# A change to a kernel

A Trainium2 kernel in raw Bass. Each change is traced through the code before it is run; then its result is given, and at the end why.

## The inputs

From the reference program:

~~~python
D_MODEL = 1024
BATCH = 1
SEQ = 256
DEPTH = 1
EPS = 1e-6
ROPE_THETA = 10000.0
Q_BLOCK = 128
A_HEADS = 8
A_HEAD_DIM = 64
A_WIDTH = A_HEADS * A_HEAD_DIM
MOBA_BLOCK = 256
MOBA_TOPK = 3
B_HEADS = 8
B_NOPE = 64
B_ROPE = 32
B_QK = B_NOPE + B_ROPE
B_V = 64
B_Q_RANK = 384
B_KV_RANK = 256
B_WIDTH = B_HEADS * B_V
D_FF = 4 * D_MODEL
IN_SPLITS = (A_WIDTH, A_WIDTH, A_WIDTH, B_Q_RANK, B_KV_RANK, B_ROPE, D_MODEL, D_MODEL)
IN_WIDTH = sum(IN_SPLITS)
kernel_name = "hybrid_gated_moba_mla_block"
_drawn_inputs = setup_inputs
def setup_inputs(seed: int = 0) -> dict:
    key = jax.random.key(seed)
    ks = jax.random.split(key, 15)
    def dense(k, fan_in, shape):
        return jax.random.normal(k, shape, jnp.float32) * fan_in ** -0.5
    def gain(k, shape):
        return 1.0 + 0.02 * jax.random.normal(k, shape, jnp.float32)
    return {
        "x": jax.random.normal(ks[0], (BATCH, SEQ, D_MODEL), jnp.float32),
        "g_mix": gain(ks[1], (DEPTH, D_MODEL)),
        "w_in": dense(ks[2], D_MODEL, (DEPTH, D_MODEL, IN_WIDTH)),
        "b_gate": 0.02 * jax.random.normal(ks[3], (DEPTH, 2, D_MODEL), jnp.float32),
        "g_cq": gain(ks[4], (DEPTH, B_Q_RANK)),
        "w_q_up": dense(ks[5], B_Q_RANK, (DEPTH, B_Q_RANK, B_HEADS * B_QK)),
        "g_ckv": gain(ks[6], (DEPTH, B_KV_RANK)),
        "w_kv_up": dense(ks[7], B_KV_RANK, (DEPTH, B_KV_RANK, B_HEADS * (B_NOPE + B_V))),
        "w_o_a": dense(ks[8], A_WIDTH, (DEPTH, A_WIDTH, D_MODEL)),
        "w_o_b": dense(ks[9], B_WIDTH, (DEPTH, B_WIDTH, D_MODEL)),
        "w_out": dense(ks[10], D_MODEL, (DEPTH, D_MODEL, D_MODEL)),
        "g_mlp": gain(ks[11], (DEPTH, D_MODEL)),
        "w_ff1": dense(ks[12], D_MODEL, (DEPTH, D_MODEL, D_FF)),
        "w_ff2": dense(ks[13], D_FF, (DEPTH, D_FF, D_MODEL)),
        "g_final": gain(ks[14], (D_MODEL,)),
    }
def setup_inputs(seed=0):
    import zlib
    import numpy as np
    out = dict(_drawn_inputs(seed))
    spreads = {}
    factors = {'g_mix': 8.0, 'b_gate': 8.0, 'g_cq': 8.0, 'g_ckv': 8.0, 'g_mlp': 9.054, 'g_final': 8.278}
    for name, (base, spread) in spreads.items():
        noise = np.random.default_rng([zlib.crc32(name.encode()), seed]).standard_normal(out[name].shape)
        drawn = base * np.exp(spread * noise) if base else spread * noise
        out[name] = jnp.asarray(drawn.astype(out[name].dtype))
    for name, factor in factors.items():
        out[name] = (out[name] * factor).astype(out[name].dtype)
    return out
~~~

## The kernel

This version passes the check below. Parts that the changes do not touch are left out, as marked.

~~~python
from contextlib import ExitStack
import numpy as np
import concourse.bass as bass
from concourse import mybir
F32 = mybir.dt.float32
F32R = mybir.dt.float32r
BF16 = mybir.dt.bfloat16
ALU = mybir.AluOpType
ACT = mybir.ActivationFunctionType
AX_X = mybir.AxisListType.X
P = 128
SEQ, D = 256, 1024
TT = SEQ // P
KT = D // P
A_HEADS, A_DIM = 8, 64
A_WIDTH = A_HEADS * A_DIM
B_HEADS, B_NOPE, B_ROPE, B_V = 8, 64, 32, 64
B_QK = B_NOPE + B_ROPE
Q_RANK, KV_RANK = 384, 256
D_FF = 4 * D
EPS = 1e-6
# ... lines 22 to 25 left out
ROOT_D = float(D) ** 0.5
QUART = 256
HALF = 512
# ... lines 29 to 34 left out
NGATE = 2 * D // HALF
# ... lines 36 to 39 left out
SLOTS = 4
SLOT_W = 2048
# ... lines 42 to 61 left out
S_BANK = 4
# ... lines 63 to 65 left out
QK_BANK = (7, 4, 5, 6)
# ... lines 67 to 70 left out
X_PARTS = ((0, 0, KT), (1, 0, 4), (1, 4, KT))
# ... lines 72 to 74 left out
X_BANK = {(0, 0): 4, (0, 1): 5, (0, 2): 2, (0, 3): 3, (1, 0): 4, (1, 1): 5, (1, 2): 3, (1, 3): 3}
X_COL = {(1, 3): P}
BOTH_BANK = {4: 6, 5: 7, 6: 2, 7: 2}
BOTH_READY = {4: 1, 5: 2, 6: 4, 7: 4}
ROW_BANK = (2, 3, 0, 1)
U_BANK = 4
# ... lines 81 to 94 left out
def hybrid_block(nc, x, g_mix, w_in, b_gate, g_cq, w_q_up, g_ckv, w_kv_up, w_o_a, w_o_b, w_out,
# ... lines 96 to 104 left out
    with ExitStack() as ctx:
        def sb(name, shape, dt):
            return ctx.enter_context(nc.sbuf_tensor(name, shape, dt))
        def sem(name):
            return ctx.enter_context(nc.semaphore(name))
        raw = sb("raw", [P, SLOTS, SLOT_W], F32)
        whi = sb("whi", [P, SLOTS, SLOT_W], F32R)
        wlo = sb("wlo", [P, SLOTS, SLOT_W], F32R)
        xs = sb("xs", [P, TT, D], F32)
# ... lines 114 to 119 left out
        prob = sb("prob", [P, 4, HALF], F32)
# ... lines 121 to 132 left out
        ssq = sb("ssq", [P, 15], F32)
        var = sb("var", [P, 12], F32)
# ... lines 135 to 138 left out
        with ExitStack() as mixer:
            gates = mixer.enter_context(nc.sbuf_tensor("gates", [P, TT, 2 * D], F32))
            v_a = mixer.enter_context(nc.sbuf_tensor("v_a", [P, TT, A_WIDTH], F32))
            v_b = mixer.enter_context(nc.sbuf_tensor("v_b", [P, TT, B_HEADS * B_V], F32))
            qkT_a = mixer.enter_context(nc.sbuf_tensor("qkT_a", [P, 2, 4, SEQ], F32))
        t3_raw = sb("t3_raw", [P, 2, HALF], F32)
        t24_raw = sb("t24_raw", [P, 2, HALF], F32)
        t_hi = sb("t_hi", [P, 2, 3 * HALF], F32R)
        t_lo = sb("t_lo", [P, 2, 3 * HALF], F32R)
        ps = ctx.enter_context(nc.psum_tensor("ps", [P, 8, HALF], F32))
        N_MIX, N_CQ, N_CKV, N_MLP, N_FIN = 0, 2, 4, 6, 8
        R_QA, R_QB = 10, 12
        SSQ_MLP, SSQ_FIN = 6, 10
        cq_rows = gates[:, 1, 0:TT * Q_RANK].rearrange("p (t n) -> p t n", t=TT)
        ckv_rows = gates[:, 1, TT * Q_RANK:TT * (Q_RANK + KV_RANK)].rearrange("p (t n) -> p t n", t=TT)
        g_mlp_row = qkT_b[:, 1, 0:4, :].rearrange("p a b -> p (a b)")
        g_fin_row = qkT_b[:, 1, 4:8, :].rearrange("p a b -> p (a b)")
        oT_hi = lat_hi[:, :, :].rearrange("p (path k) s -> p path k s", path=2)
        oT_lo = lat_lo[:, :, :].rearrange("p (path k) s -> p path k s", path=2)
        t3_hi, t3_lo = ([t[:, p, 0:HALF] for p in range(2)] for t in (t_hi, t_lo))
        t24_hi, t24_lo = ([t[:, p, HALF:3 * HALF] for p in range(2)] for t in (t_hi, t_lo))
# ... lines 160 to 165 stand in the diff
        gmix_landed = sem("gmix_landed")
        glat_landed = sem("glat_landed")
        gains_turned = sem("gains_turned")
        gcol_ready = sem("gcol_ready")
        warm_ready = sem("warm_ready")
        tab_landed = sem("tab_landed")
        bias_landed = sem("bias_landed")
        grow_landed = sem("grow_landed")
        k_landed = [sem(f"k_landed{k}") for k in range(3)]
        k_high = [sem(f"k_high{k}") for k in range(2)]
        k_low = sem("k_low")
        even_high = sem("even_high")
        even_low = sem("even_low")
        first_landed = sem("first_landed")
        raw_landed = [sem(f"raw_landed{s}") for s in range(SLOTS)]
        out_stored = sem("out_stored")
        zeroed = sem("zeroed")
        const_ready = sem("const_ready")
# ... lines 184 to 192 left out
        ssq_done = sem("ssq_done")
# ... lines 194 to 237 left out
        uT_lo_done = sem("uT_lo_done")
        ff_done = sem("ff_done")
        w1_hi = sem("w1_hi")
        w1_lo = sem("w1_lo")
        w2_hi = sem("w2_hi")
        w2_lo = sem("w2_lo")
        last_hi = sem("last_hi")
        last_lo = sem("last_lo")
        t3_landed = [sem(f"t3_landed{p}") for p in range(2)]
        t1_summed = [sem(f"t1_summed{p}") for p in range(2)]
        t3_summed = [sem(f"t3_summed{p}") for p in range(2)]
        t_part = sem("t_part")
        t24_ready = sem("t24_ready")
        s_part = sem("s_part")
        left_hi = sem("left_hi")
        left_lo = sem("left_lo")
        rows0_done = sem("rows0_done")
        rows0_read = sem("rows0_read")
# ... lines 256 to 267 stand in the diff
        fin_rows = sem("fin_rows")
        fin_rows_act = sem("fin_rows_act")
        out_stored_act = sem("out_stored_act")
        ACT_READ = {CQ: (lat_rows, 2), CKV: (lat_rows, 4), VA: (act_read, 2), QB0: (rows_act, 2),
                    QB1: (rows_act, 4), KVB0: (rows_act, 6), KVB1: (rows_act, 8)}
        DVE_READ = {CKV: (krope_done, 2), KA: (rows_dve, 2), QA: (rows_dve, 4), QB0: (rows_dve, 6),
                    QB1: (rows_dve, 8)}
        DVE_READ.update({GATE0 + q: (gate_lin, TT * (q + 1)) for q in range(NGATE)})
        def used(u):
            for c in range(CHUNKS):
                first, n, _ = UNITS_OF[c]
                if first <= u < first + n:
                    if u < first + n - 1:
                        return chunk_half, 1 + sum(UNITS_OF[b][1] == 2 for b in range(c))
                    return chunk_done, TT * (c + 1)
            if u < U_OUT:
                return y_done, 4 + u - U_WO + 1
            if u < U_FF:
                return mix_done, 3 + (u - U_OUT) // 2
# ... lines 287 to 313 left out
        def _(sp):
            def load_unit(u):
                s, src = u % SLOTS, unit_source(u)
                dst = raw[:, s, 0:unit_width(u)].rearrange("p (k n) -> p k n", k=src.shape[1])
                if u >= SLOTS:
                    sp.wait_ge(wlo_ready, 2 * (u - SLOTS) + 2)
                sp.dma_start(dst, src).then_inc(raw_landed[s], 16)
            def load_first(u, k0, k1, landed):
                src = unit_source(u)
                dst = raw[:, u, 0:unit_width(u)].rearrange("p (k n) -> p k n", k=src.shape[1])
                sp.dma_start(dst[:, k0:k1, :], src[:, k0:k1, :]).then_inc(landed, 16)
            def load_x(i):
                t, cols = X_PARTS[i][0], slice(X_PARTS[i][1] * P, X_PARTS[i][2] * P)
                sp.dma_start(xs[:, t, cols], x_v[:, t, cols]).then_inc(x_landed[i], 16)
            def ff_slot(j):
                return raw[:, (U_FF + j) % SLOTS, :]
            def load_w1(c, p):
# ... lines 331 to 334 left out
                cols = c * HALF + p * 256
                sp.dma_start(ff_slot(p).rearrange("p (k n) -> p k n", k=KT),
                             w1_v[:, :, cols:cols + 256]).then_inc(raw_landed[(U_FF + p) % SLOTS], 16)
# ... lines 338 to 340 left out
            def load_w2(c, p):
                if c == 1:
                    sp.wait_ge(wlo_ready, 2 * (U_FF + 2 + p) + 2)
                elif c > 1:
# ... lines 345 to 347 left out
                if 1 <= c < FAST:
                    sp.dma_start(t3_raw[:, p, :], w2_rows(c, p)[:, 0, HALF:D]).then_inc(t3_landed[p], 16)
# ... lines 350 to 376 left out
            for n in range(2):
                sp.wait_ge(fin_rows_act, n + 1)
                sp.dma_start(out_v[:, 0, n * HALF:(n + 1) * HALF],
                             final_rows[:, 0, n * HALF:(n + 1) * HALF]).then_inc(out_stored, 16)
            for n in range(2):
                cols = slice(HALF + n * QUART, HALF + (n + 1) * QUART)
                sp.wait_ge(fin_rows, n + 1)
                sp.dma_start(out_v[:, 1, cols], final_rows[:, 1, cols]).then_inc(out_stored, 16)
# ... lines 385 to 387 left out
        def _(pool):
# ... lines 389 to 405 left out
            def inverse_root(src, dst, w, width, rest=EPS):
                pool.tensor_scalar(var[:, dst:dst + w], src, 1.0 / width, rest, ALU.mult,
                                   ALU.add).then_inc(var_done, 1)
                n_var[0] += 1
                pool.wait_ge(var_done, n_var[0])
                pool.tensor_tensor(rstd[:, dst:dst + w], var[:, dst:dst + w], neg_half[:, 0:w],
# ... lines 412 to 414 left out
            def scaled(src, dst, factor):
                pool.tensor_scalar(rstd[:, dst:dst + TT], rstd[:, src:src + TT], factor, None,
                                   ALU.mult).then_inc(rstd_done, 1)
                n_rstd[0] += 1
            pool.wait_ge(ssq_done, 2)
            inverse_root(ssq[:, N_MIX:N_MIX + TT], N_MIX, TT, D)
            scaled(N_MIX, R_QA, SCALE_A)
            pool.wait_ge(ssq_done, 4)
            inverse_root(ssq[:, N_CQ:N_CQ + TT], N_CQ, TT, Q_RANK)
            scaled(N_CQ, R_QB, SCALE_B)
            pool.wait_ge(ssq_done, 6)
            inverse_root(ssq[:, N_CKV:N_CKV + TT], N_CKV, TT, KV_RANK)
# ... lines 427 to 432 left out
            pool.dma_start(g_fin_row, g_final.partition_broadcast(P)).then_inc(grow_landed, 16)
            def sum_blocks(c, p):
# ... lines 435 to 437 left out
                pool.dma_start(raw[:, s, HALF:2 * HALF], rows_of[:, 0, 0:HALF], accum_op=ALU.add)\
                    .then_inc(t1_summed[p], 16)
                pool.wait_ge(t3_landed[p], 16 * c)
                pool.dma_start(t3_raw[:, p, :], rows_of[:, 1, HALF:D], accum_op=ALU.add)\
                    .then_inc(t3_summed[p], 16)
            for t in range(TT):
                first = ssq[:, SSQ_MLP + 2 * t:SSQ_MLP + 2 * t + 1]
                pool.wait_ge(ssq_done, 6 + 2 * t + 1)
                pool.tensor_scalar(var[:, 10:11], first, 1.0 / D, EPS, ALU.mult, ALU.add).then_inc(var_done, 1)
                n_var[0] += 1
                pool.wait_ge(var_done, n_var[0])
                pool.wait_ge(ssq_done, 6 + 2 * t + 2)
                inverse_root(ssq[:, SSQ_MLP + 2 * t + 1:SSQ_MLP + 2 * t + 2], N_MLP + t, 1, D, var[:, 10:11])
            for c in range(1, FAST):
                for p in range(2):
                    sum_blocks(c, p)
            pool.wait_ge(grow_landed, 32)
            pool.tensor_scalar(g_fin_row, g_fin_row, ROOT_D, None, ALU.mult).then_inc(gfin_ready, 1)
            pool.wait_ge(gfin_ready, 1)
# ... lines 457 to 467 stand in the diff
            pool.tensor_tensor(rstd[:, N_FIN + 1:N_FIN + 2], var[:, N_FIN + 1:N_FIN + 2], neg_half[:, 0:1],
                               ALU.pow).then_inc(fin_rstd, 1)
        RSTD_MIX, RSTD_QA, RSTD_CQ, RSTD_QB, RSTD_CKV, RSTD_MLP, RSTD_FIN = 1, 2, 3, 4, 5, 6, 8
        @block.scalar
        def _(act):
            def copy(dst, src, scale=1.0):
                return nc.scalar.activation(dst, src, ACT.Copy, scale=scale)
            def high(u, h):
                s, w = u % SLOTS, unit_width(u) // 2
                if h == 0:
                    act.wait_ge(raw_landed[s], 16 * (u // SLOTS + 1))
                    if u >= SLOTS:
                        act.wait_ge(*used(u - SLOTS))
                copy(whi[:, s, h * w:(h + 1) * w], raw[:, s, h * w:(h + 1) * w]).then_inc(whi_ready, 1)
            def high_unit(u):
                high(u, 0)
                high(u, 1)
            def squares(src, n, col, junk):
                nc.scalar.activation(junk, src, ACT.Square, accum_out=ssq[:, col:col + 1]).then_inc(ssq_done, 1)
# ... lines 487 to 489 left out
            def qkT_copy(e):
                act.wait_ge(qk_turned, e + 1)
                bank = QK_BANK[e % 4]
                src = ps[:, bank, :].rearrange("p (b s) -> p b s", b=4)
                if e < 4:
                    which, t = 1 - e // 2, e % 2
                    copy(qkT_a[:, which, :, t * P:(t + 1) * P], src).then_inc(qkT_ready, 1)
                elif e < 8:
                    c, t = (e - 4) // 2, e % 2
                    copy(qkT_b[0:B_QK, 0, 4 * c:4 * c + 4, t * P:(t + 1) * P],
                         src[0:B_QK, :, :]).then_inc(qkT_ready, 1)
                else:
                    c, t = (e - 8) // 2, e % 2
                    for odd in range(2):
                        m = copy(qkT_b[0:B_NOPE, 1, 4 * c + odd:4 * c + 4:2, t * P:(t + 1) * P],
                                 src[odd * B_NOPE:(odd + 1) * B_NOPE, 0:2, :])
                    m.then_inc(qkT_ready, 1)
            def up_rows(c, t):
                src = chunk(c, t).rearrange("p (h n) -> p h n", h=4)
                slot = 2 * ((c - QB0) % 2) + t
                dst = rows[:, slot, 0:4 * B_QK].rearrange("p (h n) -> p h n", h=4)[:, :, 0:B_NOPE]
                if c >= KVB0:
                    dst = rows[:, slot, 0:4 * B_NOPE].rearrange("p (h n) -> p h n", h=4)
# ... lines 513 to 516 left out
                    copy(v_b[:, t, h * B_V:(h + 4) * B_V].rearrange("p (h n) -> p h n", h=4),
                         src[:, :, B_NOPE:B_NOPE + B_V], r)
# ... lines 519 to 522 left out
                copy(dst, src[:, :, 0:B_NOPE], r).then_inc(rows_act, 1)
# ... lines 524 to 541 left out
            def first_high(k):
                w = slice(k * Q_RANK, (k + 1) * Q_RANK)
# ... lines 544 to 551 left out
            def second_high(k):
                w = slice((k - 4) * Q_RANK, (k - 3) * Q_RANK)
# ... lines 554 to 565 left out
            for t in range(TT):
                high_unit(2 + t)
                squares(xs[:, t, :], D, N_MIX + t, rows[:, 2 * t:2 * t + 2, :].rearrange("p a b -> p (a b)"))
# ... lines 569 to 573 left out
            for t in range(TT):
                squares(cq_rows[:, t, :], Q_RANK, N_CQ + t, prob[:, 2 + t, 0:Q_RANK])
# ... lines 576 to 581 left out
            for t in range(TT):
                squares(ckv_rows[:, t, :], KV_RANK, N_CKV + t, prob[:, 2 + t, 0:KV_RANK])
# ... lines 584 to 619 left out
            def exps(g):
# ... lines 621 to 625 left out
                for i, h in enumerate(heads):
                    cols = slice(i * keys, (i + 1) * keys)
                    e = nc.scalar.activation(prob[:, g % 2, cols], ps[:, S_BANK + g % 2, cols], ACT.Exp,
                                             bias=negmax[:, g, i:i + 1],
                                             accum_out=rowsum[:, 2 * path + t, h:h + 1])
# ... lines 631 to 642 left out
            def pT_copy(g):
# ... lines 644 to 646 left out
                copy(prob[:, 2 + g % 2, :], ps[:, T_BANK[g % 2], :]).then_inc(pT_ready, 1)
# ... lines 648 to 682 left out
            def res_squares(i, done, col):
                act.wait_ge(done, i + 1)
                t, n = divmod(i, 2)
                squares(xs[:, t, n * HALF:(n + 1) * HALF], HALF, col + i, prob[:, i, :])
            res_squares(0, res_done, SSQ_MLP)
            res_squares(1, res_done, SSQ_MLP)
# ... lines 689 to 693 left out
            res_squares(2, res_done, SSQ_MLP)
            high(31, 1)
            res_squares(3, res_done, SSQ_MLP)
# ... lines 697 to 699 left out
            def relu(c, p):
                act.wait_ge(u_done, c * 2 + p + 1)
                nc.scalar.activation(prob[:, p, :], ps[:, 4 + p, :], ACT.Relu).then_inc(u_act, 1)
# ... lines 703 to 728 left out
            def relu_square(c, p):
                act.wait_ge(u_done, c * 2 + p + 1)
                nc.scalar.activation(prob[:, p, :], ps[:, U_BANK, :], ACT.Relu).then_inc(u_act, 1)
                act.wait_ge(u_act, c * 2 + p + 1)
                nc.scalar.activation(rows[:, 2 * p + 1, :], prob[:, p, :], ACT.Square).then_inc(u_sq, 1)
# ... lines 734 to 777 left out
            mlp_chunk(1, first=True)
            with act.Fori(2, FAST - 1) as c:
                mlp_chunk(c)
            mlp_chunk(FAST - 1, last=True)
            u_high(0)
            act.wait_ge(w2_used, 2 * FAST)
            copy(p1_copy, ps[:, P1, :]).then_inc(p1_read, 1)
            high_last(1)
            relu_square(FAST, 1)
            u_high(1)
            def final_act(t, n):
                if t == 0:
                    act.wait_ge(fin_gain, n + 1)
                else:
                    act.wait_ge(fin_scaled, 1)
                act.wait_ge(fin_rstd, t + 1)
                cols = slice(n * HALF, (n + 1) * HALF)
                copy(final_rows[:, t, cols], final_rows[:, t, cols],
                     rstd[:, N_FIN + t:N_FIN + t + 1]).then_inc(fin_rows_act, 1)
# ... lines 797 to 812 stand in the diff
            act.dma_start(out_v[:, 1, 0:HALF], final_rows[:, 1, 0:HALF]).then_inc(out_stored_act, 16)
        @block.vector
        def _(dve):
            def low(u, h):
                s, w = u % SLOTS, unit_width(u) // 2
                dve.wait_ge(whi_ready, 2 * u + h + 1)
                nc.vector.tensor_tensor(wlo[:, s, h * w:(h + 1) * w], raw[:, s, h * w:(h + 1) * w],
                                        whi[:, s, h * w:(h + 1) * w].bitcast(F32),
                                        ALU.subtract).then_inc(wlo_ready, 1)
            def low_unit(u):
                low(u, 0)
                low(u, 1)
            def chunk(c, t):
                dve.wait_ge(chunk_done, TT * c + t + 1)
                return ps[:, 2 * (c % 2) + t, 0:SHAPE[c][0]]
            n_rot = [0]
            def rotate(src, dst, tab, t, r, heads, dim, tmp_a, tmp_b, done, before):
                if before:
                    dve.wait_ge(done, before)
# ... lines 832 to 836 left out
                nc.vector.scalar_tensor_tensor(out=a, in0=src, scalar=r, in1=cos, op0=ALU.mult, op1=ALU.mult)
                nc.vector.scalar_tensor_tensor(out=b[:, :, 0:half], in0=src[:, :, half:dim], scalar=r,
                                               in1=sin[:, :, 0:half], op0=ALU.mult, op1=ALU.mult)
                nc.vector.scalar_tensor_tensor(out=b[:, :, half:dim], in0=src[:, :, 0:half], scalar=r,
                                               in1=sin[:, :, half:dim], op0=ALU.mult,
                                               op1=ALU.mult).then_inc(rope_part, 1)
                n_rot[0] += 1
                dve.wait_ge(rope_part, n_rot[0])
                nc.vector.tensor_tensor(dst, a, b, ALU.add).then_inc(done, 1)
            def rotate_a(c):
                for t in range(TT):
                    src = chunk(c, t).rearrange("p (h n) -> p h n", h=A_HEADS)
                    col = (N_MIX if c == KA else R_QA) + t
                    slot = 2 * (c - KA) + t
                    rotate(src, rows[:, slot, :].rearrange("p (h n) -> p h n", h=A_HEADS), tab_a, t,
                           rstd[:, col:col + 1], A_HEADS, A_DIM, prob[:, 0, :],
                           prob[:, 1, :], rows_dve, slot)
            def rotate_qb(c):
                for t in range(TT):
                    src = chunk(c, t).rearrange("p (h n) -> p h n", h=4)[:, :, B_NOPE:B_QK]
                    slot = 2 * (c - QB0) + t
                    dve.wait_ge(rows_act, slot + 1)
                    dst = rows[:, slot, 0:4 * B_QK].rearrange("p (h n) -> p h n", h=4)[:, :, B_NOPE:B_QK]
                    rotate(src, dst, tab_b, t, rstd[:, R_QB + t:R_QB + t + 1], 4, B_ROPE,
                           prob[:, 0, 0:4 * B_ROPE], prob[:, 1, 0:4 * B_ROPE], rows_dve, 4 + slot)
            nc.vector.memset(warm[:, :], 0.0).then_inc(warm_ready, 1)
            def split_low(k, rows_of, src, hi_done):
                dve.wait_ge(xT_hi_done, hi_done)
                nc.vector.scalar_tensor_tensor(out=xT_lo[:, k, rows_of], in0=src, scalar=gcol[:, k:k + 1],
                                               in1=xT_hi[:, k, rows_of].bitcast(F32),
                                               op0=ALU.mult, op1=ALU.subtract).then_inc(xT_lo_done, 1)
            def x_low(t, k):
                col = X_COL.get((t, k), 0)
                split_low(k, slice(t * P, (t + 1) * P), ps[:, X_BANK[t, k], col:col + P],
                          TURNED.index((t, 3 if t and k == 2 else k)) + 1)
            def x_low_both(k):
                split_low(k, slice(0, SEQ), ps[:, BOTH_BANK[k], k % 2 * SEQ:(k % 2 + 1) * SEQ],
                          len(TURNED) + BOTH_READY[k])
            def first_low(k):
                w = slice(k * Q_RANK, (k + 1) * Q_RANK)
                dve.wait_ge(*(k_high[k], 1) if k < 2 else (whi_ready, k - 1))
                nc.vector.tensor_tensor(wlo[:, 0, w], raw[:, 0, w], whi[:, 0, w].bitcast(F32),
# ... lines 879 to 889 left out
            for k in range(4, KT):
                x_low_both(k)
                w = slice((k - 4) * Q_RANK, (k - 3) * Q_RANK)
                dve.wait_ge(*(even_high, k // 2 - 1) if k % 2 == 0 else (whi_ready, k // 2 + 1))
                nc.vector.tensor_tensor(wlo[:, 1, w], raw[:, 1, w], whi[:, 1, w].bitcast(F32),
# ... lines 895 to 906 left out
            for k in range(5):
                dve.wait_ge(latT_hi, min(k // 2 * 2 + 2, 5))
                nc.vector.scalar_tensor_tensor(out=lat_lo[:, k, :],
# ... lines 910 to 912 left out
                                               op0=ALU.mult, op1=ALU.subtract).then_inc(latT_lo, 1)
# ... lines 914 to 929 left out
            def row_max(g):
                path, t, heads = GROUPS[g]
                keys, n = P * (t + 1), len(heads)
                src = ps[:, S_BANK + g % 2, :].rearrange("p (h k) -> p h k", h=n)
                diag = src[:, :, t * P:keys]
                dve.wait_ge(scored, g // 2 + 1)
                nc.vector.tensor_tensor(diag, diag, bcast(causal[:, :], n), ALU.add).then_inc(masked, 1)
                dve.wait_ge(masked, g + 1)
                nc.vector.tensor_reduce(negmax[:, g, 0:n], src, AX_X, ALU.max, negate=True).then_inc(max_ready, 1)
            def p_scale(g):
                path, t, heads = GROUPS[g]
                keys, n = P * (t + 1), len(heads)
                of = slice(heads[0], heads[-1] + 1, 2)
# ... lines 943 to 946 left out
                p = prob[:, g % 2, :].rearrange("p (h k) -> p h k", h=n)
                nc.vector.tensor_tensor(p, p, r.unsqueeze(2).broadcast_to([P, n, keys]),
                                        ALU.mult).then_inc(p_scaled, 1)
# ... lines 950 to 956 left out
            def gate_rows(q):
                for t in range(TT):
                    g = gates[:, t, q * HALF:(q + 1) * HALF]
                    nc.vector.scalar_tensor_tensor(out=g, in0=chunk(GATE0 + q, t),
                                                   scalar=rstd[:, N_MIX + t:N_MIX + t + 1], in1=g,
                                                   op0=ALU.mult, op1=ALU.add).then_inc(gate_lin, 1)
# ... lines 963 to 980 left out
            def gated(i):
# ... lines 982 to 984 left out
                for path in range(2):
# ... lines 986 to 988 left out
                    m = nc.vector.scalar_tensor_tensor(out=prob[:, path, :],
                                                       in0=gates[:, t, q * HALF:(q + 1) * HALF],
                                                       scalar=1.0, in1=ps[:, Y_BANK[i] + path, :],
                                                       op0=ALU.add, op1=ALU.mult)
                m.then_inc(m_part, 1)
                dve.wait_ge(m_part, i + 1)
                nc.vector.tensor_tensor(rows[:, i, :], prob[:, 0, :], prob[:, 1, :], ALU.add)\
                    .then_inc(m_rows, 1)
            def turned_low(j, hi_done, ready, t, half, scale):
                dve.wait_ge(hi_done, j + 1)
                nc.vector.scalar_tensor_tensor(out=xT_lo[:, 4 * half:4 * half + 4, t * P:(t + 1) * P],
# ... lines 1000 to 1002 left out
                                               op0=ALU.mult, op1=ALU.subtract).then_inc(ready, 1)
# ... lines 1004 to 1016 left out
            def residual(i, done, ready):
                t, n = divmod(i, 2)
                dve.wait_ge(done, i + 1)
                xr = xs[:, t, n * HALF:(n + 1) * HALF]
                nc.vector.tensor_tensor(xr, ps[:, ROW_BANK[i], :], xr, ALU.add).then_inc(ready, 1)
            def h_norm(t):
# ... lines 1023 to 1026 left out
                for n in range(2):
                    cols = slice(n * HALF, (n + 1) * HALF)
                    nc.vector.scalar_tensor_tensor(out=rows[:, 2 * t + n, :], in0=xs[:, t, cols],
                                                   scalar=rstd[:, N_MLP + t:N_MLP + t + 1],
                                                   in1=g_mlp_row[:, cols], op0=ALU.mult, op1=ALU.mult)\
                        .then_inc(h_rows, 1)
            residual(0, mix_done, res_done)
            residual(1, mix_done, res_done)
            dve.wait_ge(res_done, 2)
            h_norm(0)
            residual(2, mix_done, res_done)
# ... lines 1038 to 1042 left out
            residual(3, mix_done, res_done)
# ... lines 1044 to 1050 left out
            def low_w1(c, p, halves=(0, 1)):
                s, w = (U_FF + p) % SLOTS, SLOT_W // 2
                for h in halves:
                    dve.wait_ge(w1_hi, c * 4 + 2 * p + h - 3)
                    nc.vector.tensor_tensor(wlo[:, s, h * w:(h + 1) * w], raw[:, s, h * w:(h + 1) * w],
                                            whi[:, s, h * w:(h + 1) * w].bitcast(F32),
                                            ALU.subtract).then_inc(w1_lo, 1)
            def block_sums(c, p, first=False):
# ... lines 1059 to 1064 left out
                nc.vector.tensor_tensor(t2, b12, b22, ALU.add).then_inc(t_part, 1)
                dve.wait_ge(t_part, c * 2 + p - 1)
                nc.vector.tensor_tensor(t4, t2, b21, ALU.add).then_inc(t24_ready, 1)
            def low_blocks(c, p, n):
                s, w = (U_FF + 2 + p) % SLOTS, SLOT_W // 2
                dve.wait_ge(w2_hi, n + 1)
                nc.vector.tensor_tensor(wlo[:, s, w:], raw[:, s, w:], whi[:, s, w:].bitcast(F32),
                                        ALU.subtract).then_inc(w2_lo, 1)
                dve.wait_ge(w2_hi, n + 2)
                nc.vector.tensor_tensor(wlo[:, s, 0:w], raw[:, s, 0:w], whi[:, s, 0:w].bitcast(F32),
# ... lines 1075 to 1085 left out
            def low_last(p):
                s, w = (U_FF + 2 + p) % SLOTS, SLOT_W // 2
                for h in range(2):
                    dve.wait_ge(last_hi, 2 * p + h + 1)
                    nc.vector.tensor_tensor(wlo[:, s, h * w:(h + 1) * w], raw[:, s, h * w:(h + 1) * w],
                                            whi[:, s, h * w:(h + 1) * w].bitcast(F32),
                                            ALU.subtract).then_inc(last_lo, 1)
            def left_sums(c, p):
# ... lines 1094 to 1099 left out
                nc.vector.tensor_tensor(r[:, S2, :], r[:, S1, :], r[:, A11, :], ALU.add).then_inc(s_part, 1)
# ... lines 1101 to 1110 left out
            def add_rows0(t):
# ... lines 1112 to 1115 left out
                for n in range(2):
                    xr = xs[:, t, n * HALF:(n + 1) * HALF]
                    nc.vector.tensor_tensor(xr, ps[:, ROW_BANK[2 * t + n], :], xr, ALU.add).then_inc(rows0_read, 1)
            def combine_banks():
                c11, c12, c21, c22 = (xs[:, t, n * HALF:(n + 1) * HALF] for t in range(TT) for n in range(2))
                dve.wait_ge(w2_used, 2 * FAST)
                dve.wait_ge(rows0_read, 4)
                nc.vector.tensor_tensor(c11, ps[:, P2, :], c11, ALU.add).then_inc(bank_read, 1)
# ... lines 1124 to 1126 left out
                nc.vector.scalar_tensor_tensor(out=q_sum, in0=ps[:, P5, :], scalar=-1.0, in1=v_sum, op0=ALU.mult,
                                               op1=ALU.add).then_inc(bank_read, 1)
                nc.vector.scalar_tensor_tensor(out=c12, in0=ps[:, P3, :], scalar=-1.0, in1=c12, op0=ALU.mult,
                                               op1=ALU.add).then_inc(bank_read, 1)
                nc.vector.tensor_tensor(c21, ps[:, P4, :], c21, ALU.add).then_inc(bank_read, 1)
                dve.wait_ge(bank_read, 5)
                nc.vector.tensor_tensor(c21, ps[:, P7, :], c21, ALU.add).then_inc(bank_read, 1)
                nc.vector.scalar_tensor_tensor(out=c22, in0=ps[:, P7, :], scalar=-1.0, in1=c22, op0=ALU.mult,
                                               op1=ALU.add).then_inc(bank_read, 1)
            def combine_rows():
                c11, c12, c21, c22 = (xs[:, t, n * HALF:(n + 1) * HALF] for t in range(TT) for n in range(2))
                dve.wait_ge(bank_read, 7)
                nc.vector.tensor_tensor(c11, c11, p1_copy, ALU.add).then_inc(comb_part, 1)
                nc.vector.tensor_tensor(c12, c12, q_sum, ALU.add).then_inc(comb_part, 1)
                nc.vector.tensor_tensor(c21, c21, v_sum, ALU.subtract).then_inc(comb_part, 1)
                nc.vector.tensor_tensor(c22, c22, q_sum, ALU.add).then_inc(comb_part, 1)
                dve.wait_ge(comb_part, 4)
            def square(c, p):
                dve.wait_ge(u_act, c * 2 + p + 1)
                nc.vector.scalar_tensor_tensor(out=prob[:, 2 + p, :], in0=ps[:, 4 + p, :], scalar=0.0,
                                               in1=prob[:, p, :], op0=ALU.max, op1=ALU.mult)\
# ... lines 1148 to 1181 left out
            u_rows_low(1)
            low_w1(1, 1)
            block_sums(1, 0, first=True)
            low_sums(0, 0)
            low_blocks(1, 0, 2)
            add_rows0(0)
            mlp_chunk(1, first=True)
            with dve.Fori(2, FAST - 1) as c:
                mlp_chunk(c)
            mlp_chunk(FAST - 1, last=True)
            u_low(0)
            combine_banks()
            low_last(1)
            u_low(1)
            combine_rows()
            def gain(n):
                cols = slice(n * HALF, (n + 1) * HALF)
                dve.wait_ge(fin_res, n + 1)
# ... lines 1200 to 1205 stand in the diff
            gain(1)
            dve.wait_ge(ssq_done, 12)
# ... lines 1208 to 1235 stand in the diff
                m.then_inc(done, 1)
            def blocks(ap, w=P):
                return [ap[:, b * w:(b + 1) * w] for b in range(4)]
            def proj(c, k, row_blocks=range(TT)):
                first, n, kts = UNITS_OF[c]
                w, kn = SHAPE[c]
                u = first + k // kts
                if u == 0:
                    pe.wait_ge(k_low if k < 2 else wlo_ready, k % 2 + 1)
                elif u == 1:
                    pe.wait_ge(*(even_low, k // 2 - 1) if k % 2 == 0 else (wlo_ready, k // 2 + 1))
                elif k % kts == 0:
                    pe.wait_ge(wlo_ready, 2 * u + (1 if kts % 2 == 0 else 2))
                elif kts % 2 == 0 and k % kts == kts // 2:
                    pe.wait_ge(wlo_ready, 2 * u + 2)
                if k == 0 and c - 2 in ACT_READ:
                    pe.wait_ge(*ACT_READ[c - 2])
                if k == 0 and c - 2 in DVE_READ:
                    pe.wait_ge(*DVE_READ[c - 2])
                up = QB0 <= c <= KVB1
                a_hi, a_lo, k0 = (lat_hi, lat_lo, 0 if c < KVB0 else 3) if up else (xT_hi, xT_lo, 0)
                for t in row_blocks:
                    m = product(ps[:, 2 * (c % 2) + t, 0:w],
                                a_hi[:, k0 + k, t * P:(t + 1) * P], a_lo[:, k0 + k, t * P:(t + 1) * P],
                                whi[:, u % SLOTS, k % kts * w:(k % kts + 1) * w],
                                wlo[:, u % SLOTS, k % kts * w:(k % kts + 1) * w],
# ... lines 1262 to 1269 left out
            def turn_qk(e):
# ... lines 1271 to 1280 left out
                elif e >= 4:
# ... lines 1282 to 1292 left out
            def keep_busy(n, bank=0):
                for _ in range(n):
                    nc.tensor.matmul(ps[:, bank, 0:P], warm[:, :], warm[:, :], start=True, stop=True)
            keep_busy(WARM_UP[0])
            def turn_x(t, k):
                if k < 4:
                    bank, col = X_BANK[t, k], X_COL.get((t, k), 0)
                else:
                    bank, col = BOTH_BANK[k], k % 2 * SEQ + t * P
                return nc.tensor.transpose(ps[:, bank, col:col + P], xs[:, t, k * P:(k + 1) * P], ident[:, :])
# ... lines 1303 to 1314 left out
            def first_part(k):
                w = slice(k * Q_RANK, (k + 1) * Q_RANK)
                return ps[:, 0, 0:Q_RANK], xT_hi[:, k, 0:P], xT_lo[:, k, 0:P], whi[:, 0, w], wlo[:, 0, w]
            def highs(k):
                dst, a_hi, _, b_hi, _ = first_part(k)
                pe.wait_ge(xT_hi_done, TURNED.index((0, k)) + 1)
                pe.wait_ge(*(k_high[k], 1) if k < 2 else (whi_ready, k - 1))
                nc.tensor.matmul(dst, a_hi, b_hi, start=(k == 0), stop=False)
            def x_lows(k):
                dst, _, a_lo, b_hi, _ = first_part(k)
                pe.wait_ge(xT_lo_done, TURNED.index((0, k)) + 1)
                nc.tensor.matmul(dst, a_lo, b_hi, start=False, stop=False)
            def w_lows(k):
                dst, a_hi, _, _, b_lo = first_part(k)
                pe.wait_ge(*(k_low, k + 1) if k < 2 else (wlo_ready, k - 1))
                nc.tensor.matmul(dst, a_hi, b_lo, start=False, stop=False)
# ... lines 1331 to 1388 left out
            def scores(pair):
# ... lines 1390 to 1398 left out
                for i, h in enumerate(heads):
                    dst = ps[:, S_BANK + i % 2, i // 2 * keys:(i // 2 + 1) * keys]
# ... lines 1401 to 1405 left out
                    m = nc.tensor.matmul(dst, q[:, t * P:(t + 1) * P], k[:, 0:keys], start=True, stop=True)
                m.then_inc(scored, 1)
            def turn_p(g):
# ... lines 1409 to 1411 left out
                elif g % 2 == 0:
                    pe.wait_ge(pT_ready, g - 1)
                turn(T_BANK[g % 2], blocks(prob[:, g % 2, :]), P, p_turned)
            def values(pair):
# ... lines 1416 to 1424 left out
                for i in range(len(GROUPS[2 * pair][2])):
                    for kb in range(t + 1):
                        for g in (2 * pair, 2 * pair + 1):
                            h, b = GROUPS[g][2][i], i * (t + 1) + kb
                            m = nc.tensor.matmul(ps[h % 2 * 64:h % 2 * 64 + 64, O_BANK, h // 2 * P:(h // 2 + 1) * P],
                                                 v[:, kb, h * 64:(h + 1) * 64],
                                                 prob[:, 2 + g % 2, b * P:(b + 1) * P],
# ... lines 1432 to 1446 left out
            def mixer_out(i):
                t, n = divmod(i, 2)
                for path in range(2):
# ... lines 1450 to 1452 left out
                    if path == 0:
# ... lines 1454 to 1456 left out
                        elif i == 1:
# ... lines 1458 to 1460 left out
                    for k in range(4):
                        m = product(ps[:, Y_BANK[i] + path, :], oT_hi[:, path, k, t * P:(t + 1) * P],
                                    oT_lo[:, path, k, t * P:(t + 1) * P],
                                    whi[:, u % SLOTS, k * HALF:(k + 1) * HALF],
                                    wlo[:, u % SLOTS, k * HALF:(k + 1) * HALF], k == 0, k == 3)
# ... lines 1466 to 1471 left out
            def out_proj(i, k0, k1):
                t, n = divmod(i, 2)
                for k in range(k0, k1):
# ... lines 1475 to 1477 left out
                    m = product(ps[:, ROW_BANK[i], :], xT_hi[:, k, t * P:(t + 1) * P], xT_lo[:, k, t * P:(t + 1) * P],
                                whi[:, u % SLOTS, k % 4 * HALF:(k % 4 + 1) * HALF],
                                wlo[:, u % SLOTS, k % 4 * HALF:(k % 4 + 1) * HALF], k == 0, k == KT - 1)
# ... lines 1481 to 1504 left out
            def mlp_in(p):
                s = (U_FF + p) % SLOTS
                four = ps[:, U_BANK, :].rearrange("p (b s) -> p b s", b=4)
                for f, dst in enumerate((four[:, 0:4:3, :], four[:, 1:3, :])):
                    for k in range(KT):
                        w = slice(k * 256 + f * P, k * 256 + (f + 1) * P)
                        h_hi, h_lo = (h[:, k, :].rearrange("p (t s) -> p t s", t=TT) for h in (xT_hi, xT_lo))
                        m = product(dst, whi[:, s, w], wlo[:, s, w], h_hi, h_lo, k == 0, k == KT - 1)
                return m
            def mlp_out_rows(t, p):
                s = (U_FF + 2 + p) % SLOTS
                for f in range(2):
                    a = (slice(None), 2 * p + f, slice(t * P, (t + 1) * P))
                    for n in range(2):
                        w = slice(f * D + n * HALF, f * D + (n + 1) * HALF)
                        m = product(ps[:, ROW_BANK[2 * t + n], :], lat_hi[a], lat_lo[a], whi[:, s, w], wlo[:, s, w],
                                    p == 0 and f == 0, p == 1 and f == 1)
                return m
            def mlp_out_last(t, p, n):
# ... lines 1524 to 1543 stand in the diff
                mlp_in(p).then_inc(u_done, 1)
            def mlp_products(c, p, first=False, end=False):
                s = (U_FF + 2 + p) % SLOTS
                pe.wait_ge(left_lo, c * 2 + p - 1)
                pe.wait_ge(w2_lo, c * 8 + 4 * p - 4)
                for bank, a, b in PRODUCTS:
                    if first and bank in ROW_BANK:
                        pe.wait_ge(rows0_read, ROW_BANK.index(bank) + 1)
                    a = slice(a * P, (a + 1) * P)
                    if b < T3:
                        w = slice(b * HALF, (b + 1) * HALF)
                        b_hi, b_lo = whi[:, s, w], wlo[:, s, w]
                    elif b == T3:
                        b_hi, b_lo = t3_hi[p], t3_lo[p]
                    else:
                        w = slice((b - T2) * HALF, (b - T2 + 1) * HALF)
                        b_hi, b_lo = t24_hi[p][:, w], t24_lo[p][:, w]
                    m = product(ps[:, bank, :], left_hi_of[p][:, a], left_lo_of[p][:, a], b_hi, b_lo, first, end)
                m.then_inc(w2_used, 1)
            def mlp_in_rows(t, k0, k1):
                for k in range(k0, k1):
                    s, w = (U_FF + k // 4) % SLOTS, slice(k % 4 * HALF, (k % 4 + 1) * HALF)
                    if t == 0 and k % 2 == 0:
                        pe.wait_ge(wlo_ready, 2 * U_FF + k // 2 + 1)
                    m = product(ps[:, 4 + t, :], xT_hi[:, k, t * P:(t + 1) * P], xT_lo[:, k, t * P:(t + 1) * P],
                                whi[:, s, w], wlo[:, s, w], k == 0, k == KT - 1)
                if k1 == KT:
                    m.then_inc(u_done, 1)
            def turn_u(t):
                pe.wait_ge(u_sq, t + 1)
                turn(6 + t, blocks(prob[:, 2 + t, :]), P, u_turned)
# ... lines 1575 to 1585 left out
            for t in range(TT):
                pe.wait_ge(uT_lo_done, t + 1)
                for p in range(2):
# ... lines 1589 to 1595 left out
                    elif p == 0:
# ... lines 1597 to 1623 left out
_OUTS = [((1, SEQ, D), "float32")]
def kernel(**inputs):
# ... lines 1626 to 1635 left out
    for i, (shape, dtype) in enumerate(_OUTS):
# ... lines 1637 to 1641 left out
~~~

## The check

Each version is built for the chip and then run in the instruction-level simulator with its race detector on. The run must end, and the outputs must be finite and agree with the reference within bounds. A version can fail by a data race, a semaphore race, a deadlock, NaN or inf, wrong values, a read of memory that it has not written, or a refusal by the build. The simulator fills memory that was never written with NaN and refuses most reads of bytes that still belong to an earlier tile.

## Change 1, to the kernel above

~~~diff
--- before.py
+++ after.py
@@ -160,6 +160,7 @@
         left_hi_of = [lat_hi[:, 4 - 4 * p:8 - 4 * p, :].rearrange("p a b -> p (a b)") for p in range(2)]
         left_lo_of = [lat_lo[:, 4 - 4 * p:8 - 4 * p, :].rearrange("p a b -> p (a b)") for p in range(2)]
         left_raw = [rows[:, 2 * p:2 * p + 2, :].rearrange("p a b -> p (a b)") for p in range(2)]
+        tail_bank = ps[:, U_BANK, P:P + QUART]
         p1_copy, v_sum, q_sum = t3_raw[:, 0, :], t3_raw[:, 1, :], t24_raw[:, 0, :]
         final_rows = qkT_b[:, 0, :, :].rearrange("p (t a) b -> p t (a b)", t=TT)
         x_landed = [sem(f"x_landed{i}") for i in range(len(X_PARTS))]
@@ -256,12 +257,12 @@
         p1_read = sem("p1_read")
         bank_read = sem("bank_read")
         comb_part = sem("comb_part")
+        last_part = sem("last_part")
+        pre_added = sem("pre_added")
         fin_res = sem("fin_res")
         fin_scaled = sem("fin_scaled")
         fin_gain = sem("fin_gain")
         fin_sum = sem("fin_sum")
-        fin_ssq = sem("fin_ssq")
-        fin_eps = sem("fin_eps")
         fin_rstd = sem("fin_rstd")
         gfin_ready = sem("gfin_ready")
         fin_part = sem("fin_part")
@@ -457,11 +458,8 @@
             pool.wait_ge(fin_sum, 1)
             pool.tensor_tensor(rstd[:, N_FIN:N_FIN + 1], var[:, N_FIN:N_FIN + 1], neg_half[:, 0:1],
                                ALU.pow).then_inc(fin_rstd, 1)
-            pool.wait_ge(fin_res, 3)
-            pool.tensor_tensor(final_rows[:, 1, 0:HALF], xs[:, 1, 0:HALF], g_fin_row[:, 0:HALF],
-                               ALU.mult).then_inc(fin_scaled, 1)
             pool.wait_ge(fin_part, 1)
-            pool.wait_ge(fin_ssq, 1)
+            pool.wait_ge(ssq_done, 15)
             pool.tensor_tensor(var[:, N_FIN + 1:N_FIN + 2], ssq[:, SSQ_FIN + 4:SSQ_FIN + 5], var[:, 11:12],
                                ALU.add).then_inc(fin_sum, 1)
             pool.wait_ge(fin_sum, 2)
@@ -797,16 +795,12 @@
             res_squares(0, fin_res, SSQ_FIN)
             res_squares(1, fin_res, SSQ_FIN)
             final_act(0, 0)
-            res_squares(2, fin_res, SSQ_FIN)
-            act.wait_ge(ssq_done, 13)
-            nc.scalar.activation(var[:, 10:11], ssq[:, SSQ_FIN + 2:SSQ_FIN + 3], ACT.Copy,
-                                 bias=D * EPS).then_inc(fin_eps, 1)
-            act.wait_ge(fin_res, 4)
-            squares(xs[:, 1, HALF:HALF + QUART], QUART, SSQ_FIN + 3, prob[:, 3, 0:QUART])
-            act.wait_ge(fin_eps, 1)
-            act.wait_ge(ssq_done, 14)
-            nc.scalar.activation(var[:, 11:12], ssq[:, SSQ_FIN + 3:SSQ_FIN + 4], ACT.Identity,
-                                 bias=var[:, 10:11]).then_inc(fin_part, 1)
+            act.wait_ge(ff_done, 3)
+            squares(ps[:, ROW_BANK[2], :], HALF, SSQ_FIN + 2, prob[:, 2, :])
+            act.wait_ge(ff_done, 4)
+            squares(ps[:, ROW_BANK[3], 0:QUART], QUART, SSQ_FIN + 3, prob[:, 3, 0:QUART])
+            act.wait_ge(ff_done, 5)
+            squares(tail_bank, QUART, SSQ_FIN + 4, prob[:, 3, QUART:HALF])
             final_act(0, 1)
             final_act(1, 0)
             act.wait_ge(fin_rows_act, 3)
@@ -1200,6 +1194,9 @@
                 nc.vector.tensor_tensor(final_rows[:, 0, cols], xs[:, 0, cols], g_fin_row[:, cols],
                                         ALU.mult).then_inc(fin_gain, 1)
             dve.wait_ge(gfin_ready, 1)
+            dve.wait_ge(last_part, 1)
+            nc.vector.tensor_tensor(ps[:, ROW_BANK[2], :], ps[:, ROW_BANK[2], :], xs[:, 1, 0:HALF],
+                                    ALU.add).then_inc(pre_added, 1)
             residual(0, ff_done, fin_res)
             gain(0)
             residual(1, ff_done, fin_res)
@@ -1208,28 +1205,30 @@
             nc.vector.scalar_tensor_tensor(out=var[:, N_FIN:N_FIN + 1], in0=ssq[:, SSQ_FIN:SSQ_FIN + 1], scalar=D * EPS,
                                            in1=ssq[:, SSQ_FIN + 1:SSQ_FIN + 2], op0=ALU.add,
                                            op1=ALU.add).then_inc(fin_sum, 1)
-            residual(2, ff_done, fin_res)
-            residual(3, ff_done, fin_res)
-            tail = xs[:, 1, D - QUART:D]
-            dve.wait_ge(ff_done, 5)
-            dve.wait_ge(fin_res, 4)
-            nc.vector.tensor_tensor(tail, ps[:, U_BANK, 0:QUART], tail, ALU.add).then_inc(fin_res, 1)
-            dve.wait_ge(fin_res, 5)
-            nc.vector.scalar_tensor_tensor(out=prob[:, 0, 0:QUART], in0=tail, scalar=1.0, in1=tail,
-                                           op0=ALU.mult, op1=ALU.mult,
-                                           accum_out=ssq[:, SSQ_FIN + 4:SSQ_FIN + 5]).then_inc(fin_ssq, 1)
+            dve.wait_ge(last_part, 2)
+            nc.vector.tensor_tensor(ps[:, ROW_BANK[3], 0:QUART], ps[:, ROW_BANK[3], 0:QUART],
+                                    xs[:, 1, HALF:HALF + QUART], ALU.add).then_inc(pre_added, 1)
+            nc.vector.tensor_tensor(tail_bank, ps[:, ROW_BANK[3], QUART:HALF], xs[:, 1, D - QUART:D],
+                                    ALU.add).then_inc(pre_added, 1)
+            dve.wait_ge(ff_done, 3)
+            nc.vector.tensor_tensor(final_rows[:, 1, 0:HALF], ps[:, ROW_BANK[2], :], g_fin_row[:, 0:HALF],
+                                    ALU.mult).then_inc(fin_scaled, 1)
+            dve.wait_ge(ssq_done, 14)
+            nc.vector.scalar_tensor_tensor(out=var[:, 11:12], in0=ssq[:, SSQ_FIN + 2:SSQ_FIN + 3], scalar=D * EPS,
+                                           in1=ssq[:, SSQ_FIN + 3:SSQ_FIN + 4], op0=ALU.add,
+                                           op1=ALU.add).then_inc(fin_part, 1)
             dve.wait_ge(fin_rstd, 2)
-            for n in range(2):
+            for n, src in enumerate((ps[:, ROW_BANK[3], 0:QUART], tail_bank)):
                 cols = slice(HALF + n * QUART, HALF + (n + 1) * QUART)
-                nc.vector.scalar_tensor_tensor(out=final_rows[:, 1, cols], in0=xs[:, 1, cols],
+                nc.vector.scalar_tensor_tensor(out=final_rows[:, 1, cols], in0=src,
                                                scalar=rstd[:, N_FIN + 1:N_FIN + 2], in1=g_fin_row[:, cols],
                                                op0=ALU.mult, op1=ALU.mult).then_inc(fin_rows, 1)
         @block.tensor
         def _(pe):
-            def product(dst, a_hi, a_lo, b_hi, b_lo, start, stop):
-                nc.tensor.matmul(dst, a_hi, b_hi, start=start, stop=False)
-                nc.tensor.matmul(dst, a_hi, b_lo, start=False, stop=False)
-                return nc.tensor.matmul(dst, a_lo, b_hi, start=False, stop=stop)
+            def product(dst, a_hi, a_lo, b_hi, b_lo, start, stop, on_sums=False):
+                nc.tensor.matmul(dst, a_hi, b_hi, start=start, stop=False, skip_group_check=on_sums)
+                nc.tensor.matmul(dst, a_hi, b_lo, start=False, stop=False, skip_group_check=on_sums)
+                return nc.tensor.matmul(dst, a_lo, b_hi, start=False, stop=stop, skip_group_check=on_sums)
             def turn(bank, srcs, width, done):
                 for b, src in enumerate(srcs):
                     m = nc.tensor.transpose(ps[0:width, bank, b * P:(b + 1) * P], src, ident[:, :])
@@ -1524,20 +1523,25 @@
                 s, halves = (U_FF + 2 + p) % SLOTS, p == 1 and t == 1 and n == 1
                 if p == 0:
                     pe.wait_ge(bank_read, 2 * t + n + 1)
+                elif t == 1:
+                    pe.wait_ge(pre_added, 1 + n)
                 for part in range(1 + halves):
                     for f in range(2):
                         w = slice(f * D + n * HALF, f * D + (n + 1) * HALF)
                         bank, cols = ROW_BANK[2 * t + n], slice(0, HALF)
                         if halves:
                             w = slice(w.start + part * QUART, w.start + (part + 1) * QUART)
-                            bank, cols = (bank, U_BANK)[part], slice(0, QUART)
+                            bank, cols = ((bank, slice(0, QUART)), (U_BANK, slice(P, P + QUART)))[part]
+                            if part == 1:
+                                pe.wait_ge(pre_added, 3)
                         b = ((A11, A21), (A12, A22))[f][t]
                         a = slice(b * P, (b + 1) * P)
                         m = product(ps[:, bank, cols], left_hi_of[p][:, a], left_lo_of[p][:, a], whi[:, s, w],
-                                    wlo[:, s, w], f == 0 and (p == 0 or part == 1),
-                                    f == 1 and p == 1)
+                                    wlo[:, s, w], f == 0 and p == 0, f == 1 and (p == 1 or t == 1), p == 1 and t == 1)
                     if p == 1:
                         m.then_inc(ff_done, 1)
+                    elif t == 1:
+                        m.then_inc(last_part, 1)
             def mlp_in_unit(c, p):
                 pe.wait_ge(w1_lo, c * 4 + 2 * p - 2)
                 pe.wait_ge(u_act, c * 2 + p)
~~~

### Trace

1. Hunks in order.
- New view `tail_bank = ps[:, U_BANK, P:P + QUART]`: bank 4, columns 128 to 383.
- Semaphores `last_part`, `pre_added` added; `fin_ssq`, `fin_eps` removed.
- Pool: the `final_rows[:, 1, 0:HALF]` multiply goes, and `fin_ssq` becomes `ssq_done` 15.
- Scalar: squares now read PSUM bank 0 (`ROW_BANK[2]`), bank 1 columns 0:256 (`ROW_BANK[3]`) and `tail_bank`, after `ff_done` 3, 4, 5. The two bias activations go.
- Vector, first hunk: bank 0 += `xs[:, 1, 0:HALF]` after `last_part` 1, giving `pre_added` 1.
- Vector, second hunk: bank 1 columns 0:256 += xs (`pre_added` 2); `tail_bank` = bank 1 columns 256:512 + xs (`pre_added` 3); then `fin_scaled`, `fin_part`, and final rows read from PSUM.
- Tensor: `product` gains `on_sums`, passed as `skip_group_check`.
- `mlp_out_last`: waits on `pre_added`, tail moved to columns 128:384, start only at p = 0, and `last_part` increments.

2. Do the accumulating matmuls find their written bits set? Banks 0 and 1: at p = 0, t = 1, `f == 0 and p == 0` starts over the full 512 columns, so all bits of the bank are set. The vector add changes data and no bits (the Trainium skill, PSUM page), and p = 1 with start False accumulates onto the sum. This closes for banks 0 and 1.

3. The tail in bank 4 is never started in this phase. Its bits come from `mlp_in(1)`, which writes f = 0 into `four[:, 0:4:3, :]` (columns 0:128 and 384:512) and then f = 1 into `four[:, 1:3, :]` (128:384). The f = 1 start at k = 0 clears the whole bank's bits and sets only 128:384. Those are exactly the `tail_bank` columns, so the accumulation lands on the vector sum. The odd offset P is explained.

4. Is bank 4 free when the vector engine writes `tail_bank`? ACT reads it in `relu_square(FAST, 1)` and waits `u_act` before the Square, then runs `u_high(1)`. The vector engine runs `u_low(1)` before `combine_rows()`. The body of `u_low` is left out; a low part that subtracts the high part has to follow `u_high(1)`. No fault is shown.

5. Deadlock on the new waits? PE p = 0, t = 1 needs `bank_read` 3 and 4, given by `combine_banks()` ahead of everything new. `last_part` then reaches 1 and 2. The vector engine passes `last_part` 1, adds, then waits `ff_done` 1 and 2 for t = 0, p = 1, which need no `pre_added`. It then waits `ssq_done` 12, which ACT gives after `fin_res` 2. PE (1,0) needs `pre_added` 1, already given. PE (1,1) needs 2 and, for part 1, 3; both come after waits already satisfiable. The call order is left out, but the `ff_done` counts 1 to 5 imply (0,0), (0,1), (1,0), (1,1). No cycle.

6. Semaphore counts. `ssq_done` is 10 before the final phase, 11 and 12 for t = 0, then 13, 14, 15 from ACT alone. `dve.wait_ge(ssq_done, 14)` covers columns SSQ_FIN+2 and +3, and Pool's 15 covers +4. The total is (D*EPS + s2 + s3) + s4, the same sum as before. `fin_scaled` 1 comes from the vector engine before `final_act(1, 0)`. `fin_sum` 1 is the vector engine's and 2 is Pool's, after `fin_part`, which follows it on the vector queue. These hold.

7. Operand rules. Each vector instruction that reads PSUM has one PSUM tensor input (bank 0, 1 or `tail_bank`) and one from SBUF, and writes fp32 to PSUM or SBUF. ACT reads fp32 PSUM. These are legal. The stop at p = 0 followed by start False carries `skip_group_check` True in the later matmuls, since `p == 1 and t == 1` covers all of them.

8. Bank 1 around `pre_added` 2 and 3. The vector engine issues
`nc.vector.tensor_tensor(ps[:, ROW_BANK[3], 0:QUART], ...).then_inc(pre_added, 1)`, bringing the count to 2, and then
`nc.vector.tensor_tensor(tail_bank, ps[:, ROW_BANK[3], QUART:HALF], ...)`, bringing it to 3. PE at p = 1, t = 1, n = 1 waits `pre_added` 1 + n = 2, then in part 0 writes `ps[:, 1, 0:256]`. Only part 1 waits for 3. Is PE's part 0 ordered against the vector read of bank 1 columns 256:512? PE's wait is met by the first add, the vector read needs nothing from PE, and part 0 has no other wait. Nothing orders them.

9. Do disjoint columns save it? The Trainium skill, PSUM page, says that a TensorE write and a VectorE read in one bank and quadrant collide even at disjoint columns, with an error and wrong read data. All four quadrants are shared. The passing code also keeps such pairs apart: `3 if t and k == 2 else k` makes the low of block 2 in bank 3 wait for block 3's turn in the same bank, and the old tail went to another bank while bank 1 was being read.

10. Is the overlap likely in time? The vector engine reaches `pre_added` 2 only after `ff_done` 2, `residual(1)`, `gain(1)`, ACT's square and the `ssq_done` 12 wait. PE has just a few matmuls to run in that time, the six of (1,0) among them, so it probably stands at `pre_added` 2. When the count arrives, PE writes bank 1 just as the vector engine starts its 256-column read. An overlap is the natural schedule.

11. Bank 0 after `ff_done` 3. ACT: `squares(ps[:, ROW_BANK[2], :], ...)`. Vector: `final_rows[:, 1, 0:HALF]` from `ps[:, ROW_BANK[2], :]`. Both wait only on `ff_done` 3, so two engines read one bank unordered. The same page counts reads against reads as collisions. The passing `rotate_qb` waits `rows_act` before reading a bank that ACT also reads, though the row columns are disjoint. This is a second conflict of the same kind.

12. The rest of the tail. ACT's square of bank 1 follows `ff_done` 4 while PE writes bank 4, a different bank. The final vector reads of bank 1 and `tail_bank` follow `fin_rstd` 2, hence `ssq_done` 15, so ACT is finished. These are clean.

13. Weighing: the arithmetic, written bits and counts hold. The bank 1 pair (PE part 0 write against the vector read of 256:512) is unordered and met first; the bank 0 read pair follows. The forecast is a PSUM bank conflict reported as a race. The remaining doubt is whether the detector counts disjoint columns of one bank.

Verdict before the run: it fails with a data race (chance of passing: 17 in 100).

### Result

The version failed with a data race.

~~~text
PsumBankConflict: PSUM bank conflict (core 0): PE WRITE(ps) and the earlier DVE READ(ps) both use PSUM bank 1, partitions 0-31, and nothing orders them: the earlier instruction is DVE instruction #400 and engine PE is only synchronized with DVE instructions through #399.
Prior Instruction I-1682 : DVE TensorTensor out=[dt.float32@ps_set+2176:[[4096, 128], [1, 256]]] in=[dt.float32@ps_set+768:[[4096, 128], [1, 256]], dt.float32@xs_set+1792:[[2048, 128], [1, 256]]] op=AluOpType.add  update:S[pre_added]++1
Current Instruction I-3562 :  PE Matmult wait:S[pre_added]>=2 out=[dt.float32@ps_set+512:[[4096, 128], [1, 256]]] in=[dt.float32r@whi_set+2560:[[8192, 128], [1, 256]], dt.float32r@lat_hi_set+896:[[2048, 128], [1, 128]]] start_tensor_calc=False stop_tensor_calc=False tile_size=(128, 128) tile_position=(0, 0) 
~~~

## Trying a fix

Steps 8 and 9 found it: DVE #400 reads bank 1 (`ps_set+768`) while the PE matmul to `ps_set+512`, released by `pre_added` 2, writes it. That write must wait for `pre_added` 3. Step 11's bank 0 read pair needs the vector read to follow `ssq_done` 13.

~~~diff
--- before.py
+++ after.py
@@ -1211,5 +1211,5 @@
             nc.vector.tensor_tensor(tail_bank, ps[:, ROW_BANK[3], QUART:HALF], xs[:, 1, D - QUART:D],
                                     ALU.add).then_inc(pre_added, 1)
-            dve.wait_ge(ff_done, 3)
+            dve.wait_ge(ssq_done, 13)
             nc.vector.tensor_tensor(final_rows[:, 1, 0:HALF], ps[:, ROW_BANK[2], :], g_fin_row[:, 0:HALF],
                                     ALU.mult).then_inc(fin_scaled, 1)
@@ -1525,5 +1525,5 @@
                     pe.wait_ge(bank_read, 2 * t + n + 1)
                 elif t == 1:
-                    pe.wait_ge(pre_added, 1 + n)
+                    pe.wait_ge(pre_added, 1 + 2 * n)
                 for part in range(1 + halves):
                     for f in range(2):
~~~

`pre_added` 3 completes both vector accesses to bank 1 before part 0, and it depends on nothing later than `last_part` 2 and `ff_done` 2. `ssq_done` 13 puts the scalar read of bank 0 first and carries `ff_done` 3 with it. No cycle appears, since that square needs only the third PE product. The remaining risk is how the simulator treats accumulation onto vector sums, and left-out lines guarding bank 4, so a pass is likely. Chance of passing: 84 in 100.

The patched version passed the check.

The pass confirms that the reported pair in bank 1 is ordered; the patched version was not run on a chip. The patch cures the fault and keeps the whole change, giving up part 0's overlap with the tail add. Part 1's own wait for 3 is now redundant. The bank 0 hunk was not tested alone, so no run shows that the check needs it; a collision of two reads is still one that a chip can meet. "needs only the third PE product" is false: the scalar square also follows `final_act(0, 0)`, which waits for `fin_gain` 1 and `fin_rstd` 1; there is still no cycle.

## Why change 1 failed

The deciding rule is in the Trainium skill's PSUM page: accesses to PSUM are kept apart by bank and quadrant, not by address. In the kernel before the change, p = 1 wrote bank 1 before `ff_done` 4, `residual(3, ...)` read it afterwards, and the tail went to bank 4.

A chip would be harmed if the two accesses overlap: by that page a collision raises an error and the colliding reader mostly gets wrong data. The chip behaviour was not run.

The trace in hindsight. Steps 8 and 9 decided it and hold. The result settles the doubt in step 13, since the checker does count disjoint columns of one bank. Step 4 rested on the unseen body of `u_low`, and step 5 on a left-out call order; neither bore on the fault. Step 10's overlap in time is an estimate, not run on a chip. Step 12 is wrong to call the scalar square of bank 1 clean: it waits for `ff_done` 4, which in the failing version follows only `pre_added` 2, so nothing orders it against the vector read of bank 1 columns 256:512. The patch orders this pair too, since `ff_done` 4 then follows `pre_added` 3. The second conflict, in step 11, was not reached by the message. The patched version orders that pair too, so no run shows whether the checker would have reported it.

To carry over. When a change makes another engine read or update a PSUM bank between two groups of matmuls, check that the matmul's wait count covers the last such access to that bank in any quadrant the matmul writes, not only the one on the columns it writes.
